# A change to a kernel

A Trainium2 kernel in raw Bass. Each change is traced through the code before it is run; then its result is given, and at the end why.

## The inputs

From the reference program:

~~~python
D_MODEL = 1024
BATCH = 1
SEQ = 128
DEPTH = 2
DEC_BATCH = 1
DEC_SEQ = 128
PAST_LEN = 128
GRID_W = 64
N_EVEN = (DEPTH + 1) // 2
N_ODD = DEPTH // 2
MLA_HEADS = 8
QK_NOPE = 64
QK_ROPE = 32
QK_HEAD = QK_NOPE + QK_ROPE
V_HEAD = 64
Q_LORA = 256
KV_LORA = 128
ROPE_THETA = 10000.0
MLA_WIDTH = MLA_HEADS * V_HEAD
SC_GROUPS = 8
SC_WIDTH = D_MODEL // 2
SC_KERNEL = 3
IN0_WIDTH = Q_LORA + KV_LORA + QK_ROPE + 3 * SC_WIDTH
IN0_SPLITS = (Q_LORA, Q_LORA + KV_LORA, Q_LORA + KV_LORA + QK_ROPE,
              Q_LORA + KV_LORA + QK_ROPE + SC_WIDTH, Q_LORA + KV_LORA + QK_ROPE + 2 * SC_WIDTH)
CONF_KERNEL = 31
D_FF = 2816
N_EXPERTS = 8
TOP_K = 2
D_FF_EXPERT = 3584
Q_BLOCK = 128
EPS = 1e-6
kernel_name = "hybrid_mla_shortconv_conformer_moe_dit_step"
~~~

The reference program's inputs, by name, type and shape:

~~~text
x_prompt: float32 [1, 128, 1024]
x_sample: float32 [1, 128, 1024]
cache_ckv: float32 [1, 1, 128, 128]
cache_kpe: float32 [1, 1, 128, 32]
c: float32 [1, 1024]
c_ctx: float32 [1024]
ada_w: float32 [2, 1024, 6144]
ada_b: float32 [2, 6144]
norm_mix: float32 [2, 1024]
norm_ffn: float32 [2, 1024]
w_in: float32 [1, 1024, 1952]
q_a_norm: float32 [1, 256]
w_qb: float32 [1, 256, 768]
kv_a_norm: float32 [1, 128]
w_kvb: float32 [1, 128, 1024]
q_norm: float32 [1, 96]
k_norm: float32 [1, 96]
w_sc: float32 [1, 3, 512]
w_o: float32 [1, 1024, 1024]
ffn_gu: float32 [1, 1024, 5632]
ffn_down: float32 [1, 2816, 1024]
conv_pw1: float32 [1, 1024, 2048]
conv_pw1_b: float32 [1, 2048]
conv_dw: float32 [1, 31, 1024]
conv_dw_b: float32 [1, 1024]
conv_ln_g: float32 [1, 1024]
conv_ln_b: float32 [1, 1024]
conv_pw2: float32 [1, 1024, 1024]
conv_pw2_b: float32 [1, 1024]
router: float32 [1, 1024, 8]
moe_gu: float32 [1, 8, 1024, 7168]
moe_down: float32 [1, 8, 3584, 1024]
~~~

## The kernel

This version passes the check below. Parts that the changes do not touch are left out, as marked.

~~~python
import concourse.bass as bass
from concourse import mybir
from contextlib import ExitStack
F32 = mybir.dt.float32
F32R = mybir.dt.float32r
I32 = mybir.dt.int32
ALU = mybir.AluOpType
ACT = mybir.ActivationFunctionType
AX = mybir.AxisListType.X
P = 128
D = 1024
KT = D // P
KH = KT // 2
TILES = 2
HEADS, NOPE, ROPE, VH = 8, 64, 32, 64
QK = NOPE + ROPE
# ... lines 17 to 21 left out
D_FF, D_FFE, EXPERTS = 2816, 3584, 8
UNIT = 256
UC = UNIT // P
# ... lines 25 to 27 left out
RAWS = 7
SPLITS = 6
DIAGS = 6
PIECE = 2048
# ... lines 32 to 49 left out
def ffn_stream(units):
    out = []
    for u in range(units):
        out += [("a", u), ("b", u)]
        if u >= 2:
            out.append(("d", u - 2))
    return out + [("d", units - 2), ("d", units - 1)]
def plan():
# ... lines 58 to 76 left out
    order.extend([("wo", h, kh) for h in (0, 1) for kh in (0, 1)])
    ada(ADA_GATE[1])
    order.extend([("ffn", k, u) for k, u in ffn_stream(D_FF // UNIT)])
    order.extend([("pw1", k, u) for u in range(4) for k in "ab"])
    ada(ADA_CONV)
    ada(ADA_GATE[2])
    order.extend([("pw2", h, kh) for h in (0, 1) for kh in (0, 1)])
    ada(ADA_GATE[3])
    return order
ORDER = plan()
STREAM = {p: n for n, p in enumerate(ORDER)}
DIRECT = [p for p in ORDER if p[0] == "ada"]
SPLIT = [p for p in ORDER if p[0] != "ada"]
NUM = {p: n for n, p in enumerate(SPLIT)}
# ... lines 91 to 104 stand in the diff
    with ctx:
        def sb(name, shape, dt=F32, where=None):
            return (where or ctx).enter_context(nc.sbuf_tensor(name, shape, dt))
        ring = ExitStack()
        raw = sb("raw", [P, RAWS, PIECE], where=ring)
        ring.close()
        low = sb("low", [P, RAWS, PIECE], F32R)
        high = sb("high", [P, SPLITS, PIECE], F32R)
        x = sb("x", [P, TILES, D])
# ... lines 114 to 116 left out
        gate = sb("gate", [P, TILES, D])
        ph = ExitStack()
        upH = sb("upH", [P, 2, UC, TILES * P], F32R, where=ph)
        upL = sb("upL", [P, 2, UC, TILES * P], F32R, where=ph)
        ph.close()
        ph = ExitStack()
        vTpad = sb("vTpad", [P, SCC, TILES, P + 2], where=ph)
        ph.close()
        sb("up_space", [P, 4 * UC * TILES * P])
# ... lines 126 to 135 left out
        ph = ExitStack()
        z0 = sb("z0", [P, TILES, Z0], where=ph)
        kv_lat = sb("kv_lat", [P, 3, KV_LORA], where=ph)
        kpe_c = sb("kpe_c", [P, ROPE], where=ph)
        kv_gain = sb("kv_gain", [P, KV_LORA], where=ph)
        q_gain = sb("q_gain", [P, QK], where=ph)
        k_gain = sb("k_gain", [P, QK], where=ph)
        vals = sb("vals", [P, 3, HEADS, VH], where=ph)
        qT = sb("qT", [QK, TILES, HEADS, P], where=ph)
        kT = sb("kT", [QK, 3, HEADS, P], where=ph)
        work = sb("work", [P, 3 * HEADS * P], where=ph)
        ph.close()
        ph = ExitStack()
        act = sb("act", [P, 2, TILES, UNIT], where=ph)
        ph.close()
        ph = ExitStack()
        ag = sb("ag", [P, 2, TILES, 512], where=ph)
        uT = sb("uT", [P, KT, TILES, P + 2 * PAD], where=ph)
        sg = sb("sg", [P, UC, TILES, P], where=ph)
        sq = sb("sq", [P, KT, TILES * P], where=ph)
        diag = sb("diag", [P, DIAGS, P], where=ph)
        stat = sb("stat", [P, 2, TILES * P], where=ph)
        pw2_b = sb("pw2_b", [1, D], where=ph)
        ph.close()
        ph = ExitStack()
        tokH = sb("tokH", [P, TILES, D], F32R, where=ph)
        tokL = sb("tokL", [P, TILES, D], F32R, where=ph)
        slotH = sb("slotH", [P, KT, P], F32R, where=ph)
# ... lines 164 to 170 stand in the diff
        route = sb("route", [P, EXPERTS, 4], where=ph)
        rt = sb("rt", [P, 16, TILES, EXPERTS], where=ph)
        ecol = sb("ecol", [P, 4], where=ph)
        gcol = sb("gcol", [P, 4], where=ph)
# ... lines 175 to 180 stand in the diff
        stage = hid[:, :, :].rearrange("p k n -> p (k n)").rearrange("p (w t n) -> p w t n", w=2, t=TILES)
        gbT = gate[:, :, :].rearrange("p t d -> p (t d)")[:, 0:SCC * TILES * P].rearrange(
            "p (c t n) -> p c t n", c=SCC, t=TILES)
        heads_raw = work[:, 0:2 * HEADS * QK].rearrange("p (s h d) -> p s h d", s=2, h=HEADS)
        heads_sq = work[:, 2 * HEADS * QK:3 * HEADS * QK].rearrange("p (h d) -> p h d", h=HEADS)
# ... lines 186 to 191 left out
        def S(name):
            if name not in sems:
                sems[name] = ctx.enter_context(nc.semaphore(name))
            return sems[name]
# ... lines 196 to 204 left out
        def cat(ap):
            return ap.rearrange("p a b -> p (a b)")
        def w_slot(ring, n, shape):
            size = 1
            for s in shape:
                size *= s
            v = ring[:, n, 0:size]
            if len(shape) == 2:
                return v.rearrange("p (a b) -> p a b", a=shape[0])
            if len(shape) == 3:
                return v.rearrange("p (a b c) -> p a b c", a=shape[0], b=shape[1])
            return v
        def low_slot(m):
            if m < N_SPLIT:
                return STREAM[SPLIT[m]] % RAWS
            return (m - N_SPLIT + N_DENSE) % RAWS
        def width(piece):
# ... lines 222 to 225 left out
            if piece[0] == "win" and piece[1] == 0:
                return KH * Z0
            return PIECE
        def gu_parts(w_gu, ff, u, kh):
# ... lines 230 to 233 left out
        def product(eng, *piece):
            eng.wait_ge(S("piece_used"), NUM[piece] + 1)
        block = ctx.enter_context(nc.Block())
        @block.sync
        def _(sp):
            def load(n, piece):
                slot, use = n % RAWS, n // RAWS
                arrived = S(f"raw_in{slot}")
                if n >= RAWS:
                    last = ORDER[n - RAWS]
                    if last in DNUM:
                        sp.wait_ge(S("direct_used"), DNUM[last] + 1)
                    else:
                        sp.wait_ge(S("piece_used"), NUM[last] + 1)
                kind = piece[0]
                if kind in ("ffn", "pw1") and piece[1] != "d":
                    w, ff = (t["ffn_gu"][0], D_FF) if kind == "ffn" else (t["conv_pw1"][0], D)
                    dst = w_slot(raw, slot, (KH, 2, UNIT))
                    g, u = gu_parts(w, ff, piece[2], "ab".index(piece[1]))
                    sp.dma_start(dst[:, :, 0, :], g).then_inc(arrived, 16)
                    sp.dma_start(dst[:, :, 1, :], u).then_inc(arrived, 16)
                    return 32
                if kind == "ffn":
                    dst = w_slot(raw, slot, (UC, D))
                    src = t["ffn_down"][0].rearrange("(u c p) n -> u p c n", p=P, c=UC)[piece[2]]
                elif kind == "ada":
                    (l, c), kh = piece[1], piece[2]
                    dst = w_slot(raw, slot, (KH, 512))
                    src = col_part(t["ada_w"][l], kh, c * 512, 512)
                elif kind == "win":
                    c0, cw = W_CHUNK[piece[1]]
                    dst = w_slot(raw, slot, (KH, cw))
                    src = col_part(t["w_in"][0], piece[2], c0, cw)
                elif kind == "qb":
                    dst = w_slot(raw, slot, (2, HEADS * QK))
                    src = t["w_qb"][0].rearrange("(k p) n -> p k n", p=P)
                elif kind == "kvb":
                    dst = w_slot(raw, slot, (1, D))
                    src = t["w_kvb"][0].rearrange("(k p) n -> p k n", p=P)
                else:
                    w = t["w_o"][0] if kind == "wo" else t["conv_pw2"][0]
                    dst = w_slot(raw, slot, (KH, 512))
                    src = col_part(w, piece[2], piece[1] * 512, 512)
                sp.dma_start(dst, src).then_inc(arrived, 16)
                return 16
            for n, piece in enumerate(ORDER):
                load(n, piece)
            def expert_load(e, first, i, free):
                kind, u = STREAM_E[i]
# ... lines 283 to 298 stand in the diff
                    last = ORDER[first + i - RAWS]
                    if last in DNUM:
                        sp.wait_ge(S("direct_used"), DNUM[last] + 1)
                    else:
                        sp.wait_ge(S("piece_used"), NUM[last] + 1)
                lead = RAWS if passes == 0 else 0
                for i in range(lead):
                    expert_load(0, first, i, lambda: dense_free(i))
                for i in range(lead, PER_E if lead else 0):
                    expert_load(0, first, i, lambda: sp.wait_ge(S("piece_used"), split + i - RAWS + 1))
                with sp.Fori(1 if lead else 0, EXPERTS) as e:
                    for i in range(PER_E):
                        expert_load(e, first, i,
                                    lambda: sp.wait_ge(S("piece_used"), e * PER_E + (split + i - RAWS + 1)))
            experts(0)
            sp.wait_ge(S("flag_ready"), 1)
            most = sp.value_load(flag[0:1, 0:1], min_val=0, max_val=TILES * P)
            with sp.If(most > 1):
                experts(1)
            sp.wait_ge(S("y_ready"), 1)
            sp.dma_start(outs[0][0], x[:, 0, :]).then_inc(S("y_out"), 16)
            sp.dma_start(outs[1][0], x[:, 1, :]).then_inc(S("y_out"), 16)
            sp.wait_ge(S("y_out"), 32)
        def loads_of(piece):
            return 2 if piece[0] in ("ffn", "pw1") and piece[1] != "d" else 1
        def arrived_value(n):
            return 16 * sum(loads_of(ORDER[m]) for m in range(n % RAWS, n + 1, RAWS))
        def slot_total(slot):
# ... lines 327 to 334 stand in the diff
        def _(pool):
            st = Steps(pool)
            st.do(pool.memset(small[:, 48:64], -0.5), "exponent")
            def inverse_root(c0, cw, need):
                pool.wait_ge(S("ms_ready"), need)
                st.mark(pool.tensor_tensor(small[:, c0:c0 + cw], small[:, c0:c0 + cw], small[:, 48:48 + cw],
                                           ALU.pow), "rstd_ready")
            def gate_bias(i):
                l, c0 = i // 2, (2 if i % 2 == 0 else 5) * D
                src = t["ada_b"][l:l + 1, c0:c0 + D].partition_broadcast(P)
# ... lines 345 to 348 left out
                for tt in range(TILES):
                    pool.dma_start(gate[:, tt, :], src).then_inc(S("gate_bias"), 16)
# ... lines 351 to 366 left out
        def _(a):
# ... lines 368 to 379 left out
            for name, src in rows.items():
                a.dma_start(prow[ROWS[name]:ROWS[name] + src.shape[0], 0, :], src).then_inc(S("rows_in"), 16)
            a.dma_start(prow[0:96, 1, :], t["ada_b"].rearrange("l (r f) -> (l r) f", f=P)).then_inc(S("rows_in"), 16)
            for half in range(2):
                src = t["conv_dw"][0].rearrange("j (r f) -> (j r) f", f=P)[half * 124:(half + 1) * 124, :]
                a.dma_start(prow[0:124, 2 + half, :], src).then_inc(S("rows_in"), 16)
# ... lines 386 to 394 left out
            def high_part(n, w=PIECE):
                m = STREAM[SPLIT[n]]
                a.wait_ge(S(f"raw_in{m % RAWS}"), arrived_value(m))
                if n >= SPLITS:
                    a.wait_ge(S("piece_used"), n - SPLITS + 1)
                a.activation(high[:, n % SPLITS, 0:w], raw[:, m % RAWS, 0:w], ACT.Copy).then_inc(S("high_ready"), 1)
# ... lines 401 to 457 left out
            def head_transposes_out(i):
                dst = qT[:, i] if i < 2 else kT[:, i - 2]
                for half in range(2):
                    a.wait_ge(S("heads_T"), 2 * i + half + 1)
                    st.mark(a.activation(cat(dst[:, half * 4:half * 4 + 4, :]), bank[0:QK, 7, :], ACT.Copy),
                            "heads_out")
            def values_out(i):
                b0 = (4, 0, 2)[i]
                a.wait_ge(S("heads_in"), 3 + i)
                src = cat(bank[:, b0:b0 + 2, :]).rearrange("p (h d) -> p h d", h=HEADS)[:, :, NOPE:]
# ... lines 468 to 524 left out
            for u in range(n_units):
# ... lines 526 to 534 left out
                for v in ([u - 1] if u >= 1 else []) + ([u] if u + 1 == n_units else []):
                    a.wait_ge(S("ffn_T"), v + 1)
                    if v >= 2:
                        a.wait_ge(S("piece_used"), NUM[("ffn", "d", v - 2)] + 1)
                    src = bank[:, 6, :].rearrange("p (t c n) -> p c t n", t=TILES, c=UC)
# ... lines 540 to 544 left out
            def glu_gate(u):
                a.wait_ge(S("pw1_T"), u + 1)
                if u:
                    a.wait_ge(S("glu_ready"), UC * u)
                for c in range(UC):
                    k = u * UC + c
                    src = bank[:, 4:6, (UC + c) * P:(UC + c + 1) * P]
# ... lines 552 to 562 left out
            for u in range(4):
# ... lines 564 to 568 left out
                for tt in range(TILES):
                    st.mark(a.activation(ag[:, u % 2, tt, :], bank[:, 2 * (u % 2) + tt, :], ACT.Copy), "ag_ready")
# ... lines 571 to 575 left out
            for k in range(DVE_TILES, KT):
                for j in range(TAPS):
# ... lines 578 to 580 left out
                    st.mark(a.activation(diag[:, i % DIAGS, :], ident, ACT.Copy,
# ... lines 582 to 593 left out
            for k in range(KT):
                st.mark(a.activation(hid[:, k, :], hid[:, k, :], ACT.Silu,
# ... lines 596 to 598 left out
            for tt in range(TILES):
                st.mark(a.activation(hidH[:, :, tt * P:(tt + 1) * P], hid4[:, :, tt, :], ACT.Copy), "hid_high")
            named("pw2", 1, 1)
            def first_expert(kind, u):
                i = NUM_E[(kind, u)]
                n, m = N_DENSE + i, N_SPLIT + i
# ... lines 605 to 615 stand in the diff
            a.wait_ge(S("top2_diff"), 1)
            st.mark(a.activation(small[:, 2:4], small[:, 0:2], ACT.Exp), "top2_exp")
            def experts(first, split, passes):
                ge = passes * EXPERTS
# ... lines 620 to 631 stand in the diff
                    n, m = first + i, split + i
                    value, per = expert_value(first, i)
                    a.wait_ge(S(f"raw_in{n % RAWS}"), e * per + value)
# ... lines 635 to 648 stand in the diff
                            part(e, *STREAM_E[i])
# ... lines 650 to 669 stand in the diff
                        a.activation(outH[:, h * 512:(h + 1) * 512], bank[:, 4 + h, :], ACT.Copy).then_inc(
                            S("out_high"), 1)
                    if not last:
                        parts(e, PER_E + LEAD - 1, PER_E + LEAD, last)
                        silu(e + 1, 0)
# ... lines 675 to 681 stand in the diff
                with a.Fori(0, EXPERTS - 1) as e:
                    body(e, False)
                body(EXPERTS - 1, True)
            experts(N_DENSE, N_SPLIT, 0)
            a.wait_ge(S("flag_ready"), 1)
            most = a.value_load(flag[0:1, 0:1], min_val=0, max_val=TILES * P)
            with a.If(most > 1):
                experts(N_DENSE + EXPERTS * PER_E, N_SPLIT + EXPERTS * PER_E, 1)
        @block.vector
        def _(v):
            st = Steps(v)
            def low_part(n, w=PIECE):
                v.wait_ge(S("high_ready"), n + 1)
                v.tensor_tensor(low[:, STREAM[SPLIT[n]] % RAWS, 0:w], raw[:, STREAM[SPLIT[n]] % RAWS, 0:w],
                                high[:, n % SPLITS, 0:w].bitcast(F32), ALU.subtract).then_inc(S("low_ready"), 1)
            def named(*piece):
                low_part(NUM[piece], width(piece))
            def mean_square(i):
                v.wait_ge(S("sum_sq"), 2 * i + 2)
                st.do(v.tensor_scalar(small[:, 0:2], small[:, 16:18], 1.0 / D, EPS, ALU.mult, ALU.add), "ms_ready")
# ... lines 702 to 719 left out
            def hidden_low(high_count):
                for tt in range(TILES):
                    v.wait_ge(S("hid_high"), high_count + tt + 1)
                    st.mark(v.tensor_tensor(hidL[:, :, tt * P:(tt + 1) * P], hid4[:, :, tt, :],
                                            hidH[:, :, tt * P:(tt + 1) * P].bitcast(F32), ALU.subtract), "hid_low")
# ... lines 725 to 732 left out
            def mod_out(chunk, b):
                l, c = chunk
                v.wait_ge(S("ada_summed"), ada_n[0])
                dst = mod[:, l, {0: 0, 1: 1, 3: 2, 4: 3}[c // 2], (c % 2) * 4:(c % 2) * 4 + 4, :]
# ... lines 737 to 739 left out
            def gate_out(chunk, b):
                c0 = (chunk[1] % 2) * 512
# ... lines 742 to 744 left out
                for tt in range(TILES):
                    dst = gate[:, tt, c0:c0 + 512]
# ... lines 747 to 809 left out
            def heads_in(i):
                dst = heads_raw[:, i % 2]
                if i >= 2:
                    v.wait_ge(S("heads_T"), 2 * (i - 1))
                if i < 2:
# ... lines 815 to 818 left out
                    src = bank[:, 2 * i:2 * i + 2, 0:4 * QK]
                    st.do(v.tensor_copy(dst.rearrange("p (a h) d -> p a (h d)", a=2), src), "heads_in")
                else:
# ... lines 822 to 827 left out
                    src = cat(bank[:, b0:b0 + 2, :]).rearrange("p (h d) -> p h d", h=HEADS)[:, :, 0:NOPE]
# ... lines 829 to 832 left out
            def heads_norm(i):
# ... lines 834 to 843 left out
                if rotate:
                    half = ROPE // 4
# ... lines 846 to 909 left out
            for c in range(SCC):
                for j in range(3):
                    w = par[:, ROWS["w_sc"] + j * SCC + c:ROWS["w_sc"] + j * SCC + c + 1]
                    src = vTpad[:, c, :, j:j + P]
                    dst = hid4[:, 4 + c, :, :]
# ... lines 915 to 953 left out
            for u in range(n_units):
# ... lines 955 to 967 left out
                for w in ([u - 1] if u >= 1 else []) + ([u] if u + 1 == n_units else []):
                    v.wait_ge(S("ffn_high"), w + 1)
                    src = bank[:, 6, :].rearrange("p (t c n) -> p c t n", t=TILES, c=UC)
# ... lines 971 to 987 left out
            def glu(u):
                v.wait_ge(S("sg_ready"), UC * (u + 1))
# ... lines 990 to 994 left out
                v.wait_ge(S("glu_ready"), UC * (u + 1))
            def conv_taps(ks, j0, j1):
                for j in range(j0, j1):
                    for k in ks:
                        dst = hid4[:, k, :, :]
                        src = uT[:, k, :, j:j + P]
# ... lines 1001 to 1039 left out
            st.do(v.tensor_scalar(stat[:, 0, :], bank[:, 0, 0:TILES * P], 1.0 / D, None, ALU.mult), "ln_part")
            st.do(v.tensor_tensor(hid[:, :, :], hid[:, :, :],
                                  stat[:, 0, :].unsqueeze(1).to_broadcast([P, KT, TILES * P]), ALU.subtract),
                  "centred")
            v.wait_ge(S("ln_sum"), 2)
            st.do(v.tensor_scalar(stat[:, 0, :], bank[:, 1, 0:TILES * P], 1.0 / D, EPS, ALU.mult, ALU.add), "ln_part")
# ... lines 1046 to 1050 left out
            v.wait_ge(S("ln_silu"), KT)
            hidden_low(10)
            named("pw2", 1, 1)
            def first_expert(kind, u):
                i = NUM_E[(kind, u)]
                n, m = N_DENSE + i, N_SPLIT + i
# ... lines 1057 to 1063 stand in the diff
            ada_rows_out(ADA_GATE[3][0], 6)
# ... lines 1065 to 1073 stand in the diff
            def wide(c0):
                return small[:, c0:c0 + TILES].unsqueeze(2).to_broadcast([P, TILES, EXPERTS])
            def first_of_max(logits, c_max, c_idx, out):
                st.do(v.tensor_reduce(small[:, c_max:c_max + TILES], r(logits), AX, ALU.max), "route_part")
                st.do(v.tensor_tensor(r(EQ), r(logits), wide(c_max), ALU.is_equal), "route_part")
                st.do(v.scalar_tensor_tensor(r(EQ), r(EQ), -float(EXPERTS), iota8, ALU.mult, ALU.add), "route_part")
# ... lines 1080 to 1089 left out
            st.do(v.tensor_tensor(small[:, 0:2], small[:, 10:12], small[:, 8:10], ALU.subtract), "top2_diff")
# ... lines 1091 to 1108 left out
            def tokens_low():
                for tt in range(TILES):
                    v.wait_ge(S("tok_high"), tt + 1)
                    st.mark(v.tensor_tensor(tokL[:, tt, :], cat(bank[:, 2 * tt:2 * tt + 2, :]),
                                            tokH[:, tt, :].bitcast(F32), ALU.subtract), "tok_low")
                v.wait_ge(S("tok_T"), TILES)
                v.wait_ge(S("logits"), 1)
                st.do(v.memset(xhat[:, :, :], 0.0), "y_part")
            def experts(first, split, passes):
                ge = passes * EXPERTS
                def pick_of(e):
                    def count(m):
                        return e * 3 + (3 * ge + m)
                    v.tensor_copy(ecol[:, :], route[:, bass.ds(e, 1), :].rearrange("p a b -> p (a b)")
# ... lines 1123 to 1127 left out
                    v.tensor_scalar(pick[:, 0, :], const[:, C_IOTA:C_IOTA + P], ecol[:, 0:1], None,
                                    ALU.is_equal).then_inc(S("ecol_ready"), 1)
                    v.tensor_scalar(pick[:, 1, :], const[:, C_IOTA:C_IOTA + P], ecol[:, 1:2], None,
                                    ALU.is_equal).then_inc(S("pick_ready"), 1)
                    v.wait_ge(S("pick_ready"), e + (ge + 1))
                def part(e, kind, u):
                    i = NUM_E[(kind, u)]
                    n, m = first + i, split + i
                    v.wait_ge(S("high_ready"), e * PER_E + (m + 1))
                    v.tensor_tensor(low[:, n % RAWS, :], raw[:, n % RAWS, :],
# ... lines 1138 to 1150 stand in the diff
                            part(e, *STREAM_E[i])
# ... lines 1152 to 1166 stand in the diff
                    for h in range(2):
                        v.wait_ge(S("out_high"), e * 2 + (2 * ge + h + 1))
                        v.tensor_tensor(outL[:, h * 512:(h + 1) * 512], bank[:, 4 + h, :],
                                        outH[:, h * 512:(h + 1) * 512].bitcast(F32), ALU.subtract).then_inc(
                                            S("out_low"), 1)
                    if not last:
                        parts(e, PER_E + LEAD - 1, PER_E + LEAD, last)
                        up(e + 1, 0)
                    v.wait_ge(S("gcol_ready"), e + (ge + 1))
                    for tt in range(TILES):
                        for h in range(2):
                            i = 2 * tt + h
                            ys = xhat[:, tt, h * 512:(h + 1) * 512]
                            v.wait_ge(S("scattered"), e * 4 + (4 * ge + i + 1))
                            v.scalar_tensor_tensor(ys, bank[:, 4 + i, :], gcol[:, 2 + tt:3 + tt], ys, ALU.mult,
                                                   ALU.add).then_inc(S("y_part"), 1)
                    v.wait_ge(S("y_part"), e * 4 + (4 * ge + 5))
                pick_of(0)
                if passes:
                    parts(0, 0, LEAD)
                else:
                    tokens_low()
                    gate_out(ADA_GATE[3][1], 4)
                    parts(0, 3, LEAD)
                up(0, 0)
# ... lines 1192 to 1196 left out
            with v.If(most > 1):
                experts(N_DENSE + EXPERTS * PER_E, N_SPLIT + EXPERTS * PER_E, 1)
# ... lines 1199 to 1203 left out
        def _(pe):
# ... lines 1205 to 1207 left out
            def mm3(out, xh, xl, wh, wl, start, stop):
                pe.matmul(out, xh, wh, start=start, stop=False)
                pe.matmul(out, xh, wl, start=False, stop=False)
                return pe.matmul(out, xl, wh, start=False, stop=stop)
            ada_n, ada_outs = [0], [0]
            def ada_rows(chunk, b):
                for kh in range(2):
                    m = STREAM[("ada", chunk, kh)]
                    pe.wait_ge(S(f"raw_in{m % RAWS}"), arrived_value(m))
# ... lines 1217 to 1247 left out
            def linear(pieces, cw, out_bank):
                for kh, piece in enumerate(pieces):
                    n = NUM[piece]
                    taken(n)
                    for k in range(KH):
                        kk = kh * KH + k
# ... lines 1254 to 1258 left out
                    last.then_inc(S("piece_used"), 1)
# ... lines 1260 to 1310 left out
            last.then_inc(S("piece_used"), 1)
# ... lines 1312 to 1317 left out
            def keys_values(j):
# ... lines 1319 to 1327 left out
                else:
                    last.then_inc(S("piece_used"), 1)
            def heads_transposed(i):
                pe.wait_ge(S("heads_normed"), i + 1)
                for half in range(2):
                    if i or half:
                        pe.wait_ge(S("heads_out"), 2 * i + half)
# ... lines 1335 to 1382 left out
            for h in range(HEADS):
                for j, src in enumerate((2, 1)):
                    c0 = (h % 2) * 256 + j * P
# ... lines 1386 to 1388 left out
            def prob_T(g):
# ... lines 1390 to 1392 left out
                for m in range(4):
                    if g < 2:
                        src = prob_c[:, 4 * g + m, :]
                    else:
                        hh, j = divmod(4 * (g - 2) + m, 2)
                        src = prob_l[:, hh, j * P:(j + 1) * P]
# ... lines 1399 to 1451 left out
            def gate_up(u, kh, n):
                taken(n)
                for k in range(KH):
                    kk = kh * KH + k
                    for tt in range(TILES):
                        sl = slice(tt * P, (tt + 1) * P)
                        last = mm3(bank[:, tt, :], hidH[:, kk, sl], hidL[:, kk, sl],
                                   w_slot(high, n % SPLITS, (KH, 512))[:, k, :],
                                   w_slot(low, low_slot(n), (KH, 512))[:, k, :], kk == 0, kk == KT - 1)
                last.then_inc(S("piece_used"), 1)
            n_units = D_FF // UNIT
            def ffn_T(u):
                pe.wait_ge(S("ffn_act"), TILES * (u + 1))
                if u:
                    pe.wait_ge(S("ffn_low"), UC * u)
# ... lines 1467 to 1471 left out
            def ffn_down(u):
                n = NUM[("ffn", "d", u)]
                taken(n)
                pe.wait_ge(S("ffn_low"), UC * (u + 1))
# ... lines 1476 to 1483 left out
                last.then_inc(S("piece_used"), 1)
# ... lines 1485 to 1504 left out
            def pw1_T(u):
                pe.wait_ge(S("ag_ready"), TILES * (u + 1))
                if u:
                    pe.wait_ge(S("glu_ready"), UC * u)
# ... lines 1509 to 1515 left out
            for u in range(4):
                if u >= 2:
                    pe.wait_ge(S("ag_ready"), TILES * (u - 1))
                for kh in range(2):
                    n = NUM[("pw1", "ab"[kh], u)]
                    taken(n)
                    for k in range(KH):
                        kk = kh * KH + k
# ... lines 1524 to 1528 left out
                    last.then_inc(S("piece_used"), 1)
# ... lines 1530 to 1592 left out
            for h in range(2):
                for kh in range(2):
                    n = NUM[("pw2", h, kh)]
                    taken(n)
                    for k in range(KH):
                        kk = kh * KH + k
                        for tt in range(TILES):
                            sl = slice(tt * P, (tt + 1) * P)
                            last = mm3(bank[:, 2 + 2 * tt + h, :], hidH[:, kk, sl], hidL[:, kk, sl],
                                       w_slot(high, n % SPLITS, (KH, 512))[:, k, :],
                                       w_slot(low, low_slot(n), (KH, 512))[:, k, :], False, kk == KT - 1)
                    last.then_inc(S("piece_used"), 1)
# ... lines 1605 to 1617 left out
            for tt in range(TILES):
                for k in range(KT):
                    last = pe.transpose(bank[:, 2 * tt + k // 4, (k % 4) * P:(k % 4 + 1) * P],
                                        hid[:, k, tt * P:(tt + 1) * P], ident)
# ... lines 1622 to 1630 left out
            st.mark(pe.matmul(bank[:, 6, 2 * EXPERTS:3 * EXPERTS], ones, rt[:, M, 1], start=False, stop=True),
                    "slots")
            ada_read()
            gate_sum(4)
            pe.wait_ge(S("flag_ready"), 1)
# ... lines 1636 to 1642 stand in the diff
                            pe.wait_ge(S("tok_low"), TILES)
                        for kh in range(2):
# ... lines 1645 to 1705 stand in the diff
                    pe.wait_ge(S("back_ready"), e + (ge + 1))
                    pe.wait_ge(S("out_low"), e * 2 + (2 * ge + 2))
                    for tt in range(TILES):
                        for h in range(2):
                            b = 4 + 2 * tt + h
                            pe.matmul(bank[:, b, :], backR[:, tt, :], outH[:, h * 512:(h + 1) * 512],
                                      start=True, stop=False)
                            pe.matmul(bank[:, b, :], backR[:, tt, :], outL[:, h * 512:(h + 1) * 512],
# ... lines 1714 to 1720 stand in the diff
                with pe.Fori(0, EXPERTS - 1) as e:
                    body(e, False)
                body(EXPERTS - 1, True)
            experts(N_DENSE, N_SPLIT, 0)
            most = pe.value_load(flag[0:1, 0:1], min_val=0, max_val=TILES * P)
            with pe.If(most > 1):
                experts(N_DENSE + EXPERTS * PER_E, N_SPLIT + EXPERTS * PER_E, 1)
NAMES = ["x_prompt", "x_sample", "cache_ckv", "cache_kpe", "c", "c_ctx", "ada_w", "ada_b", "norm_mix", "norm_ffn",
         "w_in", "q_a_norm", "w_qb", "kv_a_norm", "w_kvb", "q_norm", "k_norm", "w_sc", "w_o", "ffn_gu", "ffn_down",
         "conv_pw1", "conv_pw1_b", "conv_dw", "conv_dw_b", "conv_ln_g", "conv_ln_b", "conv_pw2", "conv_pw2_b",
         "router", "moe_gu", "moe_down"]
def constants():
# ... lines 1733 to 1742 left out
    for axis, pos in enumerate((i // grid_w, i % grid_w)):
# ... lines 1744 to 1754 left out
def kernel(**inputs):
# ... lines 1756 to 1761 left out
    t = {name: nc.dram_tensor(name, arr.shape, F32, kind="ExternalInput").ap() for name, arr in arrays.items()}
    shapes = [(1, P, D), (1, P, D), (1, 1, P, KV_LORA), (1, 1, P, ROPE)]
    outs = [nc.dram_tensor(f"out{i}", s, F32, kind="ExternalOutput").ap() for i, s in enumerate(shapes)]
# ... lines 1765 to 1767 left out
~~~

## The check

Each version is built for the chip and then run in the instruction-level simulator with its race detector on. The run must end, and the outputs must be finite and agree with the reference within bounds. A version can fail by a data race, a semaphore race, a deadlock, NaN or inf, wrong values, a read of memory that it has not written, or a refusal by the build. The simulator fills memory that was never written with NaN and refuses most reads of bytes that still belong to an earlier tile.

## Change 1, to the kernel above

~~~diff
--- before.py
+++ after.py
@@ -91,14 +91,22 @@
 DNUM = {p: n for n, p in enumerate(DIRECT)}
 N_DENSE = len(ORDER)
 N_SPLIT = len(SPLIT)
-UNITS_E = D_FFE // UNIT
-STREAM_E = ffn_stream(UNITS_E)
+WIDE = 512
+WC = WIDE // P
+KQ = 2
+UNITS_E = D_FFE // WIDE
+def expert_stream():
+    out = []
+    for u in range(UNITS_E):
+        out += [("gu0", u), ("gu1", u), ("gu2", u), ("gu3", u)]
+        if u:
+            out += [("dn0", u - 1), ("dn1", u - 1)]
+    return out + [("dn0", UNITS_E - 1), ("dn1", UNITS_E - 1)]
+STREAM_E = expert_stream()
 NUM_E = {p: n for n, p in enumerate(STREAM_E)}
 PER_E = len(STREAM_E)
 assert PER_E % RAWS == 0 and PER_E % SPLITS == 0
 LEAD = 6
-def ahead(u):
-    return 3 * u + 4 if u else LEAD
 W_CHUNK = {0: (0, Z0), 1: (Z0, SC), 2: (Z0 + SC, SC), 3: (Z0 + 2 * SC, SC)}
 def build(nc, t, outs):
     ctx = ExitStack()
@@ -164,7 +172,7 @@
         slotL = sb("slotL", [P, KT, P], F32R, where=ph)
         outH = sb("outH", [P, D], F32R, where=ph)
         outL = sb("outL", [P, D], F32R, where=ph)
-        eact = sb("eact", [P, 2, UNIT], where=ph)
+        eact = sb("eact", [P, 2, WIDE], where=ph)
         pick = sb("pick", [P, TILES, P], where=ph)
         pickR = sb("pickR", [P, TILES, P], F32R, where=ph)
         backR = sb("backR", [P, TILES, P], F32R, where=ph)
@@ -175,6 +183,8 @@
         flag = sb("flag", [1, 1], I32, where=ph)
         ph.close()
         bank = ctx.enter_context(nc.psum_tensor("bank", [P, 8, 512], F32))
+        e_upH = upH[:, :, :, :].rearrange("p b c n -> p b (c n)").rearrange("p b (c n) -> p b c n", c=WC)
+        e_upL = upL[:, :, :, :].rearrange("p b c n -> p b (c n)").rearrange("p b (c n) -> p b c n", c=WC)
         ident = const[:, C_ID:C_ID + P]
         hid4 = hid[:, :, :].rearrange("p k (t n) -> p k t n", t=TILES)
         xhat = hid[:, :, :].rearrange("p k n -> p (k n)").rearrange("p (t d) -> p t d", t=TILES)
@@ -283,16 +293,17 @@
                 slot = (first + i) % RAWS
                 arrived = S(f"raw_in{slot}")
                 free()
-                if kind == "d":
+                if kind in ("dn0", "dn1"):
                     src = t["moe_down"][0].rearrange("e (u c p) n -> e u p c n", p=P, c=UC)
-                    sp.dma_start(w_slot(raw, slot, (UC, D)), src[bass.ds(e, 1), u]).then_inc(arrived, 16)
+                    half = int(kind[2])
+                    sp.dma_start(w_slot(raw, slot, (UC, D)), src[bass.ds(e, 1), 2 * u + half]).then_inc(arrived, 16)
                 else:
-                    kh = "ab".index(kind)
-                    v = t["moe_gu"][0].rearrange("e (h k p) n -> e h p k n", p=P, k=KH)[bass.ds(e, 1), kh]
-                    dst = w_slot(raw, slot, (KH, 2, UNIT))
-                    c0 = u * UNIT
-                    sp.dma_start(dst[:, :, 0, :], v[:, :, :, c0:c0 + UNIT]).then_inc(arrived, 16)
-                    sp.dma_start(dst[:, :, 1, :], v[:, :, :, D_FFE + c0:D_FFE + c0 + UNIT]).then_inc(arrived, 16)
+                    q = int(kind[2])
+                    v = t["moe_gu"][0].rearrange("e (q k p) n -> e q p k n", p=P, k=KQ)[bass.ds(e, 1), q]
+                    dst = w_slot(raw, slot, (KQ, 2, WIDE))
+                    c0 = u * WIDE
+                    sp.dma_start(dst[:, :, 0, :], v[:, :, :, c0:c0 + WIDE]).then_inc(arrived, 16)
+                    sp.dma_start(dst[:, :, 1, :], v[:, :, :, D_FFE + c0:D_FFE + c0 + WIDE]).then_inc(arrived, 16)
             def experts(passes):
                 first, split = N_DENSE + passes * EXPERTS * PER_E, N_SPLIT + passes * EXPERTS * PER_E
                 def dense_free(i):
@@ -327,8 +338,8 @@
             return 16 * sum(loads_of(ORDER[m]) for m in range(slot, N_DENSE, RAWS))
         def expert_value(first, i):
             slot = (first + i) % RAWS
-            within = sum(16 if STREAM_E[m][0] == "d" else 32 for m in range(i + 1) if (first + m) % RAWS == slot)
-            per = sum(16 if STREAM_E[m][0] == "d" else 32 for m in range(PER_E) if (first + m) % RAWS == slot)
+            within = sum(16 if STREAM_E[m][0] in ("dn0", "dn1") else 32 for m in range(i + 1) if (first + m) % RAWS == slot)
+            per = sum(16 if STREAM_E[m][0] in ("dn0", "dn1") else 32 for m in range(PER_E) if (first + m) % RAWS == slot)
             passes = (first - N_DENSE) // (EXPERTS * PER_E)
             return slot_total(slot) + passes * EXPERTS * per + within, per
         @block.gpsimd
@@ -605,11 +616,11 @@
                 a.wait_ge(S(f"raw_in{n % RAWS}"), expert_value(N_DENSE, i)[0])
                 a.wait_ge(S("piece_used"), m - SPLITS + 1)
                 a.activation(high[:, m % SPLITS, :], raw[:, n % RAWS, :], ACT.Copy).then_inc(S("high_ready"), 1)
-            first_expert("a", 0)
+            first_expert("gu0", 0)
             squares(3)
-            first_expert("b", 0)
+            first_expert("gu1", 0)
             modulate_latents(3)
-            first_expert("a", 1)
+            first_expert("gu2", 0)
             for tt in range(TILES):
                 a.wait_ge(S("tok_T"), tt + 1)
                 st.mark(a.activation(tokH[:, tt, :], cat(bank[:, 2 * tt:2 * tt + 2, :]), ACT.Copy), "tok_high")
@@ -620,12 +631,12 @@
                 def picked(e):
                     a.wait_ge(S("pick_ready"), e + (ge + 1))
                     a.activation(pickR[:, :, :], pick[:, :, :], ACT.Copy).then_inc(S("pickR_ready"), 1)
-                def gather_out(e):
+                def gather_out(e, b_high):
                     for part, dst in enumerate((slotH, slotL)):
                         for kh in range(2):
                             i = 2 * part + kh
                             a.wait_ge(S("gathered"), e * 4 + (4 * ge + i + 1))
-                            a.activation(cat(dst[:, kh * KH:(kh + 1) * KH, :]), bank[:, (6, 0)[part] + kh, :],
+                            a.activation(cat(dst[:, kh * KH:(kh + 1) * KH, :]), bank[:, (b_high, 0)[part] + kh, :],
                                          ACT.Copy).then_inc(S("slot_ready"), 1)
                 def part(e, kind, u):
                     i = NUM_E[(kind, u)]
@@ -635,14 +646,14 @@
                     a.wait_ge(S("piece_used"), e * PER_E + (m - SPLITS + 1))
                     a.activation(high[:, m % SPLITS, :], raw[:, n % RAWS, :], ACT.Copy).then_inc(S("high_ready"), 1)
                 def silu(e, u):
-                    a.wait_ge(S("piece_used"), e * PER_E + (split + NUM_E[("b", u)] + 1))
-                    a.activation(eact[:, u % 2, :], bank[:, u % 2, 0:UNIT], ACT.Silu).then_inc(S("e_silu"), 1)
+                    a.wait_ge(S("piece_used"), e * PER_E + (split + NUM_E[("gu3", u)] + 1))
+                    a.activation(eact[:, u % 2, :], bank[:, 2 * (u % 2), :], ACT.Silu).then_inc(S("e_silu"), 1)
                 def act_high(e, w):
                     a.wait_ge(S("e_T"), e * UNITS_E + (ge * UNITS_E + w + 1))
                     if w >= 2:
-                        a.wait_ge(S("piece_used"), e * PER_E + (split + NUM_E[("d", w - 2)] + 1))
-                    a.activation(upH[:, w % 2, :, 0:P], bank[:, 2 + w % 2, 0:UNIT].rearrange(
-                        "p (c n) -> p c n", c=UC), ACT.Copy).then_inc(S("e_high"), 1)
+                        a.wait_ge(S("piece_used"), e * PER_E + (split + NUM_E[("dn1", w - 2)] + 1))
+                    a.activation(e_upH[:, w % 2, :, :], bank[:, 6 + w % 2, :].rearrange(
+                        "p (c n) -> p c n", c=WC), ACT.Copy).then_inc(S("e_high"), 1)
                 def parts(e, i0, i1, last=True):
                     for i in range(i0, i1):
                         if i < PER_E:
@@ -650,20 +661,20 @@
                         elif not last:
                             part(e + 1, *STREAM_E[i - PER_E])
                 def body(e, last):
-                    for u in range(1, UNITS_E):
-                        parts(e, ahead(u - 1), ahead(u), last)
-                        silu(e, u)
-                        act_high(e, u - 1)
-                        if u == 5:
+                    for u in range(UNITS_E):
+                        if u:
+                            parts(e, 6 * u + 4, 6 * u + 6, last)
+                            silu(e, u)
+                        parts(e, 6 * u + 6, 6 * u + (10 if u + 1 < UNITS_E else 8), last)
+                        act_high(e, u)
+                        if u == 4:
                             a.wait_ge(S("back_T"), e + (ge + 1))
-                            a.activation(cat(backR[:, :, :]), bank[:, 6, 0:TILES * P], ACT.Copy).then_inc(
+                            a.activation(cat(backR[:, :, :]), bank[:, 7, 0:TILES * P], ACT.Copy).then_inc(
                                 S("back_ready"), 1)
-                        if u == 7 and not last:
+                        if u == 5 and not last:
                             picked(e + 1)
-                    parts(e, ahead(UNITS_E - 1), PER_E + 2, last)
-                    act_high(e, UNITS_E - 1)
                     if not last:
-                        gather_out(e + 1)
+                        gather_out(e + 1, 2)
                     parts(e, PER_E + 2, PER_E + LEAD - 1, last)
                     for h in range(2):
                         a.wait_ge(S("piece_used"), e * PER_E + (split + PER_E))
@@ -675,7 +686,7 @@
                 if passes:
                     parts(0, 0, LEAD)
                 picked(0)
-                gather_out(0)
+                gather_out(0, 6)
                 if not passes:
                     parts(0, 3, LEAD)
                 silu(0, 0)
@@ -1057,7 +1068,7 @@
                 v.wait_ge(S("high_ready"), m + 1)
                 v.tensor_tensor(low[:, n % RAWS, :], raw[:, n % RAWS, :],
                                 high[:, m % SPLITS, :].bitcast(F32), ALU.subtract).then_inc(S("low_ready"), 1)
-            first_expert("a", 0)
+            first_expert("gu0", 0)
             product(v, "pw2", 1, 1)
             v.wait_ge(S("hid_low"), 12)
             residual()
@@ -1065,9 +1076,9 @@
             gain_scale(3)
             mean_square(3)
             rms_scale(10)
-            first_expert("b", 0)
+            first_expert("gu1", 0)
             modulate_context(3)
-            first_expert("a", 1)
+            first_expert("gu2", 0)
             LG, M1, EQ, MASK1, LG2, MASK2, G, M, TMP, POS = range(10)
             r = lambda i: rt[:, i]
             iota8 = const[:, C_IOTA:C_IOTA + EXPERTS].unsqueeze(1).to_broadcast([P, TILES, EXPERTS])
@@ -1138,13 +1149,13 @@
                                     high[:, m % SPLITS, :].bitcast(F32), ALU.subtract).then_inc(S("low_ready"), 1)
                 def up(e, u):
                     v.wait_ge(S("e_silu"), e * UNITS_E + (ge * UNITS_E + u + 1))
-                    v.tensor_tensor(eact[:, u % 2, :], eact[:, u % 2, :], bank[:, u % 2, UNIT:2 * UNIT],
+                    v.tensor_tensor(eact[:, u % 2, :], eact[:, u % 2, :], bank[:, 2 * (u % 2) + 1, :],
                                     ALU.mult).then_inc(S("e_act"), 1)
                 def act_low(e, w):
                     v.wait_ge(S("e_high"), e * UNITS_E + (ge * UNITS_E + w + 1))
-                    v.tensor_tensor(upL[:, w % 2, :, 0:P],
-                                    bank[:, 2 + w % 2, 0:UNIT].rearrange("p (c n) -> p c n", c=UC),
-                                    upH[:, w % 2, :, 0:P].bitcast(F32), ALU.subtract).then_inc(S("e_low"), 1)
+                    v.tensor_tensor(e_upL[:, w % 2, :, :],
+                                    bank[:, 6 + w % 2, :].rearrange("p (c n) -> p c n", c=WC),
+                                    e_upH[:, w % 2, :, :].bitcast(F32), ALU.subtract).then_inc(S("e_low"), 1)
                 def parts(e, i0, i1, last=True):
                     for i in range(i0, i1):
                         if i < PER_E:
@@ -1152,15 +1163,15 @@
                         elif not last:
                             part(e + 1, *STREAM_E[i - PER_E])
                 def body(e, last):
-                    for u in range(1, UNITS_E):
-                        parts(e, ahead(u - 1), ahead(u), last)
-                        up(e, u)
-                        act_low(e, u - 1)
-                        if u == 5 and not last:
+                    for u in range(UNITS_E):
+                        if u:
+                            parts(e, 6 * u + 4, 6 * u + 6, last)
+                            up(e, u)
+                        parts(e, 6 * u + 6, 6 * u + (10 if u + 1 < UNITS_E else 8), last)
+                        act_low(e, u)
+                        if u == 4 and not last:
                             v.wait_ge(S("back_T"), e + (ge + 1))
                             pick_of(e + 1)
-                    parts(e, ahead(UNITS_E - 1), PER_E + 2, last)
-                    act_low(e, UNITS_E - 1)
                     parts(e, PER_E + 2, PER_E + LEAD - 1, last)
                     v.tensor_copy(gcol[:, :], route[:, bass.ds(e, 1), :].rearrange("p a b -> p (a b)")
                                   ).then_inc(S("gcol_ready"), 1)
@@ -1636,7 +1647,7 @@
             pe.wait_ge(S("ada4_ready"), ada_n[0])
             def experts(first, split, passes):
                 ge = passes * EXPERTS
-                def gather(e):
+                def gather(e, b_high):
                     pe.wait_ge(S("pickR_ready"), e + (ge + 1))
                     for part, src in enumerate((tokH, tokL)):
                         if part:
@@ -1645,61 +1656,63 @@
                             for k in range(KH):
                                 kk = kh * KH + k
                                 for tt in range(TILES):
-                                    last = pe.matmul(bank[:, (6, 0)[part] + kh, k * P:(k + 1) * P],
+                                    last = pe.matmul(bank[:, (b_high, 0)[part] + kh, k * P:(k + 1) * P],
                                                      src[:, tt, kk * P:(kk + 1) * P], pickR[:, tt, :],
                                                      start=tt == 0, stop=tt == TILES - 1)
                             last.then_inc(S("gathered"), 1)
                 def ready(e, m):
                     pe.wait_ge(S("low_ready"), e * PER_E + (m + 1))
-                def gate_up(e, u):
-                    for kh, kind in enumerate("ab"):
-                        m = split + NUM_E[(kind, u)]
+                def gate_up(e, u, quarters):
+                    for q in quarters:
+                        m = split + NUM_E[(f"gu{q}", u)]
                         ready(e, m)
-                        for k in range(KH):
-                            kk = kh * KH + k
-                            last = mm3(bank[:, u % 2, :], slotH[:, kk, :], slotL[:, kk, :],
-                                       w_slot(high, m % SPLITS, (KH, 512))[:, k, :],
-                                       w_slot(low, low_slot(m), (KH, 512))[:, k, :], kk == 0, kk == KT - 1)
+                        for k in range(KQ):
+                            kk = q * KQ + k
+                            for g in range(2):
+                                last = mm3(bank[:, 2 * (u % 2) + g, :], slotH[:, kk, :], slotL[:, kk, :],
+                                           w_slot(high, m % SPLITS, (KQ, 2, WIDE))[:, k, g, :],
+                                           w_slot(low, low_slot(m), (KQ, 2, WIDE))[:, k, g, :],
+                                           kk == 0, kk == KT - 1)
                         last.then_inc(S("piece_used"), 1)
                 def gate_up_first(e):
                     pe.wait_ge(S("slot_ready"), e * 4 + (4 * ge + 4))
-                    gate_up(e, 0)
+                    gate_up(e, 0, range(4))
                 def e_T(e, u):
                     pe.wait_ge(S("e_act"), e * UNITS_E + (ge * UNITS_E + u + 1))
-                    if u >= 2:
-                        pe.wait_ge(S("e_low"), e * UNITS_E + (ge * UNITS_E + u - 1))
-                    for c in range(UC):
-                        last = pe.transpose(bank[:, 2 + u % 2, c * P:(c + 1) * P],
+                    if u == 3:
+                        pe.wait_ge(S("back_ready"), e + (ge + 1))
+                    for c in range(WC):
+                        last = pe.transpose(bank[:, 6 + u % 2, c * P:(c + 1) * P],
                                             eact[:, u % 2, c * P:(c + 1) * P], ident)
                     last.then_inc(S("e_T"), 1)
                 def e_down(e, u):
-                    m = split + NUM_E[("d", u)]
-                    ready(e, m)
                     pe.wait_ge(S("e_low"), e * UNITS_E + (ge * UNITS_E + u + 1))
-                    for c in range(UC):
-                        for h in range(2):
-                            last = mm3(bank[:, 4 + h, :], upH[:, u % 2, c, 0:P], upL[:, u % 2, c, 0:P],
-                                       w_slot(high, m % SPLITS, (UC, D))[:, c, h * 512:(h + 1) * 512],
-                                       w_slot(low, low_slot(m), (UC, D))[:, c, h * 512:(h + 1) * 512],
-                                       u == 0 and c == 0, u == UNITS_E - 1 and c == UC - 1)
-                    last.then_inc(S("piece_used"), 1)
+                    for half in range(2):
+                        m = split + NUM_E[(f"dn{half}", u)]
+                        ready(e, m)
+                        for c in range(UC):
+                            cc = half * UC + c
+                            for h in range(2):
+                                last = mm3(bank[:, 4 + h, :], e_upH[:, u % 2, cc, :], e_upL[:, u % 2, cc, :],
+                                           w_slot(high, m % SPLITS, (UC, D))[:, c, h * 512:(h + 1) * 512],
+                                           w_slot(low, low_slot(m), (UC, D))[:, c, h * 512:(h + 1) * 512],
+                                           u == 0 and cc == 0, u == UNITS_E - 1 and cc == WC - 1)
+                        last.then_inc(S("piece_used"), 1)
                 def body(e, last_expert):
                     for u in range(1, UNITS_E):
-                        gate_up(e, u)
+                        gate_up(e, u, (0, 1))
+                        if u == 1:
+                            pe.wait_ge(S("y_part"), e * 4 + (4 * ge + 1))
                         e_T(e, u - 1)
-                        if u == 2:
-                            pe.wait_ge(S("y_part"), e * 4 + (4 * ge + 1))
-                        if u >= 2:
-                            e_down(e, u - 2)
                         if u == 3:
                             for tt in range(TILES):
-                                last = pe.transpose(bank[:, 6, tt * P:(tt + 1) * P], pick[:, tt, :], ident)
+                                last = pe.transpose(bank[:, 7, tt * P:(tt + 1) * P], pick[:, tt, :], ident)
                             last.then_inc(S("back_T"), 1)
+                        gate_up(e, u, (2, 3))
+                        e_down(e, u - 1)
                     e_T(e, UNITS_E - 1)
                     if not last_expert:
-                        pe.wait_ge(S("back_ready"), e + (ge + 1))
-                        gather(e + 1)
-                    e_down(e, UNITS_E - 2)
+                        gather(e + 1, 2)
                     e_down(e, UNITS_E - 1)
                     if not last_expert:
                         gate_up_first(e + 1)
@@ -1714,7 +1727,7 @@
                                       start=False, stop=True).then_inc(S("scattered"), 1)
                 if passes:
                     pe.wait_ge(S("y_part"), 4 * ge + 1)
-                gather(0)
+                gather(0, 6)
                 if not passes:
                     ada_read()
                 gate_up_first(0)
~~~

### Trace

1. The diff, in order.
- Constants: WIDE=512, WC=4, KQ=2, UNITS_E=7; a new `expert_stream()`; `ahead` removed.
- `eact` grows to [P,2,512]; new views `e_upH`/`e_upL` over `upH`/`upL`.
- SP loads: down halves `2 * u + half`, gate/up quarters `q`; `expert_value` renames kinds.
- `first_expert` calls on ACT and DVE become gu0, gu1, gu2.
- ACT: `gather_out(e, b_high)`, silu from bank 2*(u%2), `act_high` from bank 6+u%2, body re-ordered, backR copy from bank 7 at u==4.
- DVE: `up` from bank 2*(u%2)+1, `act_low` from bank 6+u%2, body re-ordered.
- PE: gather banks, quartered `gate_up`, `e_T` into banks 6/7 with a `back_ready` wait at u==3, `e_down` in halves, body re-ordered, pick transposes into bank 7.

2. Stream indices. Unit 0 has gu0..gu3 at 0..3. Unit 1 has 4..7, then dn(0) at 8,9. In general gu(u) is 6u-2..6u+1 and dn(u-1) is 6u+2, 6u+3. The last are gu(6) 34..37, dn(5) 38,39 and dn(6) 40,41. PER_E=42 divides by 7 and 6, so the assert holds. PE consumes 0..3, then per u two quarters, two quarters and two down halves, which is exactly this order, so the `piece_used` counts match their indices.

3. Shapes. A gate/up quarter is KQ*2*512=2048 elements, equal to PIECE. A down half is 2*1024=2048. D_FFE/256=14 row groups, and 2u+half reaches 13. The gu source takes 2 k-tiles for each of 4 q, covering KT=8; columns reach 6*512+512=3584. `e_upH` regroups 2*256=512 elements into 4x128. Each gate/up and down matmul writes 512 fp32, one bank. DVE `up` takes one PSUM and one SBUF input, and `act_low` the same. All legal.

4. Space. `eact` grows by 2 KiB per partition. Its phase: tokH, tokL 16 KiB, slots 8, outs 8, eact 4, picks 3, rt 1, about 40 KiB. The attention phase has work 12, kT 12, qT 8, vals 6, z0 about 3 and kv_lat 1.5, over 42 KiB. The shared region need not grow on the printed sizes.

5. Load and split lead. ACT prepares 0..5, then `silu(0,0)`, which needs piece 3 used. Body u=0: pieces 6..9 need 0..3 used, so they proceed. Body u=1: 10,11 need 4,5; silu(1) needs piece 7; 12..15 need 6..9, and piece 9 is `e_down(0)`, which needs e_low(0), produced in DVE body u=0. For a middle trip u=3: 22,23 need 16,17; silu(3) needs piece 19; 24..27 need 18..21, and 21 is dn1(2), enabled by e_low(2) from the trip before. This ring closes.

6. Banks 0..3. Can gate_up(2) overwrite banks 0,1 before `silu(0)` and `up(0)` read them? `e_T(0)` waits for e_act 1, which follows both reads, and PE issues it before gate_up(2). Closed. For `gather(e+1, 2)`, `e_T(6)` has waited for e_act 7, so banks 0..3 are all read out. For `gather(0, 6)` the high part avoids the token banks, and the low part waits on `tok_low`.

7. Banks 6,7 between experts. The scatter fills banks 4..7, and DVE reads them with y_part increments. After the memset's 1, expert e-1 leaves 4e+1. PE at u==1 waits for `e * 4 + (4 * ge + 1)` before `e_T(0)`, so banks 6, 4 and 5 are all free. Closed. Within an expert, `e_T(2)` reuses bank 6 after `e_down(0)` waited for e_low 1. Closed.

8. Bank 7 and pick. At PE body u=3 the order is gate_up(3,(0,1)), `e_T(2)` into bank 6, then the pick transposes into `bank[:, 7, ...]` with back_T. Bank 7 last held e_T(1), and `e_down(1)` at u=2 waited for e_low 2. So the write is safe. Who empties bank 7 before the next e_T in it? That is `e_T(3)`, called at body u=4. It has:
`if u == 3: pe.wait_ge(S("back_ready"), e + (ge + 1))`.
The bank is protected, but the increment must be reachable.

9. The increment of back_ready. ACT issues it under `if u == 4:` after `act_high(e, u)`, so after act_high(4). Before that, ACT body u=3 ends in `act_high(e, 3)`, whose first line is `a.wait_ge(S("e_T"), e * UNITS_E + (ge * UNITS_E + w + 1))`. For e=0, ge=0 and w=3 this asks for e_T >= 4. PE has then given e_T(0), e_T(1) and e_T(2), which is 3. The fourth is given by the last transpose of e_T(3), and that follows the wait for back_ready >= 1.

10. Could either wait be met otherwise? PE is in order in its stream: after body u=3 it runs e_down(2) and gate_up(4,(0,1)), pieces 22,23. ACT makes those at the start of its u=3 trip, and DVE follows. PE then enters e_T(3): e_act >= 4 is met by silu(3) and up(3), and it stops at back_ready >= 1. ACT passes silu(3) and parts 24..27 (piece 27 needs 21 used, given by e_down(2)) and stops at e_T >= 4. back_T is already 1, but the copy that waits for it is one whole trip later, beyond act_high(3), silu(4) and act_high(4). silu(4) itself needs piece 25, which PE uses only after e_T(3).

11. Other sources. The only printed increment of back_ready is that ACT copy, one per expert, matching the scatter's wait for e+ge+1. With e=0 no earlier expert has left a count. The removed PE wait stood before the gather, after every e_T, so it had no such cycle. DVE stops in act_low(3), waiting for e_high 4, and SP runs out of free slots. The cycle is PE e_T(3) → ACT back_ready → ACT act_high(3) → PE e_T(3).

12. Remaining places. The tail has parts 42,43 needing 36,37 used, then gather_out, then 44..46 needing 38..40. e_down(5) precedes e_T(6), and piece 40 needs only e_low(6), already issued by DVE. `picked(e+1)` at u==5 follows DVE's pick at u==4. eact slot reuse: silu(u) waits for gu3(u), which PE uses after e_T(u-2). No second fault appears.

13. Weighing. The layout, counts and banks up to expert 0's fourth transpose hold. The wait of step 8 then forms a cycle with the place of the backR copy, independent of timing and in the first expert. No race or wrong read is met before it. The forecast is that the version stops for ever at e_T(3) against act_high(3).

Verdict before the run: it deadlocks (chance of passing: 2 in 100).

### Result

The version deadlocked.

~~~text
DeadlockException: Deadlock detected!
simulate(): machine quiescent with 14 timeline(s) still parked — deadlock:
  Core 0: PE waits for ACT, ACT waits for PE.
  The program has branches, so an instruction said to be still to come may never run.
  Core 0: PE is stuck at I-8113 (Matmult, kernel.py:1685): back_ready (Sem183) is 0 and must be >= 1. ACT I-2362 (Activation, kernel.py:672) would add 1, but comes 24 instructions after I-2312, where ACT is stuck; 3 more instructions would add to it.
  Core 0: ACT is stuck at I-2312 (EventSemaphore, just before kernel.py:655): e_T (Sem180) is 3 and must be >= 4. PE I-7817 (Matmult, kernel.py:1685) adds 1 on each pass of its loop, and PE is stuck in that loop at I-8113; 27 more instructions would add to it.
  Core 0: PL is stuck at I-10513 (EventSemaphore, just after kernel.py:361): barrier_Pool_Activation_PE_DVE_SP_gather (Sem96) is 0 and must be >= 4. SP I-10510 (Drain, just after kernel.py:331) would add 1, but comes 396 instructio
~~~

## Trying a fix

Steps 8 to 11 found this fault. PE at kernel.py:1685 is `e_T(3)`, where back_ready is 0 and must be >= 1. ACT before kernel.py:655 is `act_high(e, 3)`, where e_T is 3 and must be >= 4. The copy must come before `act_high(e, 3)`.

~~~diff
--- before.py
+++ after.py
@@ -667,9 +667,9 @@
                             silu(e, u)
                         parts(e, 6 * u + 6, 6 * u + (10 if u + 1 < UNITS_E else 8), last)
-                        act_high(e, u)
-                        if u == 4:
+                        if u == 3:
                             a.wait_ge(S("back_T"), e + (ge + 1))
                             a.activation(cat(backR[:, :, :]), bank[:, 7, 0:TILES * P], ACT.Copy).then_inc(
                                 S("back_ready"), 1)
+                        act_high(e, u)
                         if u == 5 and not last:
                             picked(e + 1)
~~~

PE gives back_T before it uses piece 19, on which `silu(e, 3)` waits, so the copy's own wait is met. It then gives back_ready before ACT asks for the fourth e_T, and bank 7 is still protected from `e_T(3)`. Earlier scatters have read backR before this expert's back_T. Counts and space stay the same. The remaining risk is a second fault in the tail, the later experts or left-out lines, none of which the first run reached. Chance of passing: 88 in 100.

The patched version passed the check.

The run confirms that the experts of the first pass and the tail end without a reported fault; whether `most > 1` held, and so whether the second pass ran, is not printed. The patched version was not run on a chip. The try's "none of which the first run reached" is too wide: the left-out lines of the layers before the experts had already run when PE stopped in expert 0. The patch cures the cycle, keeps the whole change and PE's wait, and only puts the copy in front of `act_high(e, 3)`. The try's "must come before" is too strong. PE's transposes and its `back_ready` wait could both move to `u == 5`, with ACT's copy left at `u == 4`; that was not run.

## Why change 1 failed

A wait that guards a shared bank can be met only if no wait ahead of its increment, on the increment's own engine, needs work from behind the new wait. This follows from the code's waits and in-order streams. Before the change the transposes had bank 6 to themselves until the gather, and PE waited for `back_ready` only after the last `e_T`.

The Trainium skill's PSUM page calls the ScalarE queue strict FIFO, and its hang page lists unsatisfiable semaphore waits as a cause. A chip would hang as well (not run).

The trace in hindsight. The forecast was right, by the true cause. Step 9 decided it.

Step 10 is false in "after body u=3 it runs e_down(2)": `e_down(e, u - 1)` is the last call inside PE's body u=3; what follows it is gate_up(4,(0,1)).

Step 12 is false in "piece 40 needs only e_low(6)": for a non-last expert PE must first pass `gather(e + 1, 2)` with its `pickR_ready` wait, and `e_down` also calls `ready(e, m)`. Neither slip touches the cycle.

The patched version's pass in the simulator supports the remaining banks and counts.

To carry over. When a change adds or moves a wait, such as one that guards a shared PSUM bank, find the instruction that gives the increment and check that every wait ahead of it on its own engine can be met without work behind that wait.
